# Gated-delta-rule periods: a separate semaphore and a later place for the SiLU of the output gate, and a new position for the intra-chunk attention step on the vector queue

A Trainium2 kernel in raw Bass, reviewed for correctness before it was run.

## The reference

~~~python
import jax, jax.numpy as jnp
from jax import lax
import numpy as np
D_MODEL = 1024
BATCH = 1
SEQ = 512
DEPTH = 2
HEAD_DIM = 64
ATTN_HEADS = (D_MODEL // 2) // HEAD_DIM
ATTN_KV_HEADS = ATTN_HEADS // 4
WINDOW = 128
ATTN_BLOCK = 128
ROPE_THETA = 10000.0
CONV_CH = D_MODEL // 2
CONV_WIDTH = 3
Q_W = ATTN_HEADS * HEAD_DIM
KV_W = ATTN_KV_HEADS * HEAD_DIM
EVEN_IN_W = Q_W + 2 * KV_W + 3 * CONV_CH
EVEN_MIX_W = Q_W + CONV_CH
DN_HEAD_DIM = 128
DN_HEADS = D_MODEL // DN_HEAD_DIM
DN_W = DN_HEADS * DN_HEAD_DIM
DN_CONV_WIDTH = 4
DN_CHUNK = 64
ODD_IN_W = 4 * DN_W + 2 * DN_HEADS
D_FF = -(-8 * D_MODEL // (3 * 256)) * 256
EPS = 1e-6
N_EVEN = (DEPTH + 1) // 2
N_ODD = DEPTH // 2
kernel_name = 'hybrid_swa_shortconv_gdn_block'
def rms_norm(x, g):
    xf = x.astype(jnp.float32)
    y = xf * lax.rsqrt(jnp.mean(xf * xf, axis=-1, keepdims=True) + EPS) * g.astype(jnp.float32)
    return y.astype(x.dtype)
def l2_norm(x):
    return x * lax.rsqrt(jnp.sum(x * x, axis=-1, keepdims=True) + EPS)
def rope_tables(seq_len):
    inv_freq = ROPE_THETA ** (-jnp.arange(0, HEAD_DIM, 2, dtype=jnp.float32) / HEAD_DIM)
    ang = jnp.arange(seq_len, dtype=jnp.float32)[:, None] * inv_freq[None, :]
    return jnp.cos(ang), jnp.sin(ang)
def apply_rope(x, cos, sin):
    xf = x.astype(jnp.float32)
    half = HEAD_DIM // 2
    x1, x2 = xf[..., :half], xf[..., half:]
    c, s = cos[None, :, None, :], sin[None, :, None, :]
    return jnp.concatenate([x1 * c - x2 * s, x2 * c + x1 * s], axis=-1).astype(x.dtype)
def causal_depthwise_conv(u, w):
    width, ch = w.shape
    return lax.conv_general_dilated(
        u, w[:, None, :].astype(u.dtype), window_strides=(1,), padding=[(width - 1, 0)],
        dimension_numbers=('NWC', 'WIO', 'NWC'), feature_group_count=ch)
def sliding_window_attention(q, k, v, sinks):
    bsz, t, h, d = q.shape
    kvh = k.shape[2]
    grp = h // kvh
    nb = t // ATTN_BLOCK
    qb = q.reshape(bsz, nb, ATTN_BLOCK, kvh, grp, d)
    def band(z):
        pad = jnp.zeros((bsz, ATTN_BLOCK, kvh, d), z.dtype)
        zp = jnp.concatenate([pad, z], axis=1).reshape(bsz, nb + 1, ATTN_BLOCK, kvh, d)
        return jnp.concatenate([zp[:, :-1], zp[:, 1:]], axis=2)
    kb, vb = band(k), band(v)
    s = jnp.einsum('bnqkgd,bnskd->bnkgqs', qb, kb,
                   preferred_element_type=jnp.float32) * (d ** -0.5)
    blk = jnp.arange(nb)[:, None] * ATTN_BLOCK
    q_pos = blk + jnp.arange(ATTN_BLOCK)[None, :]
    k_pos = blk - ATTN_BLOCK + jnp.arange(2 * ATTN_BLOCK)[None, :]
    diff = q_pos[:, :, None] - k_pos[:, None, :]
    valid = (diff >= 0) & (diff < WINDOW) & (k_pos[:, None, :] >= 0)
    s = jnp.where(valid[None, :, None, None], s, -jnp.inf)
    sink = jnp.broadcast_to(sinks.astype(jnp.float32).reshape(kvh, grp)[None, None, :, :, None, None],
                            s.shape[:-1] + (1,))
    p = jax.nn.softmax(jnp.concatenate([s, sink], axis=-1), axis=-1)[..., :-1]
    o = jnp.einsum('bnkgqs,bnskd->bnqkgd', p.astype(v.dtype), vb)
    return o.reshape(bsz, t, h * d)
def attn_conv_mixer(h, w_in, q_gain, k_gain, sinks, conv_w, w_out, cos, sin):
    bsz, t, _ = h.shape
    proj = h @ w_in
    q, k, v, gate_b, gate_c, xin = jnp.split(
        proj, np.cumsum([Q_W, KV_W, KV_W, CONV_CH, CONV_CH]).tolist(), axis=-1)
    q = apply_rope(rms_norm(q.reshape(bsz, t, ATTN_HEADS, HEAD_DIM), q_gain), cos, sin)
    k = apply_rope(rms_norm(k.reshape(bsz, t, ATTN_KV_HEADS, HEAD_DIM), k_gain), cos, sin)
    v = v.reshape(bsz, t, ATTN_KV_HEADS, HEAD_DIM)
    y_attn = sliding_window_attention(q, k, v, sinks)
    y_conv = gate_b * causal_depthwise_conv(gate_c * xin, conv_w)
    return jnp.concatenate([y_attn, y_conv], axis=-1) @ w_out
def chunk_gated_delta_rule(q, k, v, beta, g):
    bsz, t, h, dk = q.shape
    dv = v.shape[-1]
    n = t // DN_CHUNK
    def chunks(z):
        return z.reshape(bsz, n, DN_CHUNK, h, -1).transpose(0, 1, 3, 2, 4)
    q, k, v = chunks(q), chunks(k), chunks(v)
    beta = chunks(beta[..., None])[..., 0]
    gc = jnp.cumsum(chunks(g[..., None])[..., 0], axis=-1)
    idx = jnp.arange(DN_CHUNK)
    lower = idx[:, None] >= idx[None, :]
    strict = idx[:, None] > idx[None, :]
    gamma = jnp.exp(jnp.where(lower, gc[..., :, None] - gc[..., None, :], -jnp.inf))
    kb = k * beta[..., None]
    a_mat = jnp.where(strict, jnp.einsum('bnhcd,bnhsd->bnhcs', kb, k) * gamma, 0.0)
    m_mat = a_mat + jnp.eye(DN_CHUNK, dtype=a_mat.dtype)
    rhs = jnp.concatenate([v * beta[..., None], kb * jnp.exp(gc)[..., None]], axis=-1)
    sol = lax.linalg.triangular_solve(m_mat, rhs, left_side=True, lower=True, unit_diagonal=True)
    u, w = sol[..., :dv], sol[..., dv:]
    attn_intra = jnp.einsum('bnhcd,bnhsd->bnhcs', q, k) * gamma
    q_dec = q * jnp.exp(gc)[..., None]
    k_dec = k * jnp.exp(gc[..., -1:] - gc)[..., None]
    chunk_decay = jnp.exp(gc[..., -1])
    def step(state, xs):
        qd, kd, u_i, w_i, a_i, dec = xs
        v_new = u_i - jnp.einsum('bhcd,bhde->bhce', w_i, state)
        o = jnp.einsum('bhcd,bhde->bhce', qd, state) + jnp.einsum('bhcs,bhse->bhce', a_i, v_new)
        state = state * dec[..., None, None] + jnp.einsum('bhcd,bhce->bhde', kd, v_new)
        return state, o
    xs = tuple(jnp.moveaxis(z, 1, 0) for z in (q_dec, k_dec, u, w, attn_intra, chunk_decay))
    s0 = jnp.zeros((bsz, h, dk, dv), jnp.float32)
    _, o = lax.scan(step, s0, xs)
    return o.transpose(1, 0, 3, 2, 4).reshape(bsz, t, h, dv)
def gated_deltanet_mixer(h, w_in, conv_w, a_log, dt_bias, o_gain, w_out):
    bsz, t, _ = h.shape
    proj = h @ w_in
    qkv, z, b_logit, a_logit = jnp.split(
        proj, [3 * DN_W, 4 * DN_W, 4 * DN_W + DN_HEADS], axis=-1)
    qkv = jax.nn.silu(causal_depthwise_conv(qkv, conv_w)).astype(jnp.float32)
    q, k, v = jnp.split(qkv, 3, axis=-1)
    q = l2_norm(q.reshape(bsz, t, DN_HEADS, DN_HEAD_DIM)) * (DN_HEAD_DIM ** -0.5)
    k = l2_norm(k.reshape(bsz, t, DN_HEADS, DN_HEAD_DIM))
    v = v.reshape(bsz, t, DN_HEADS, DN_HEAD_DIM)
    beta = jax.nn.sigmoid(b_logit.astype(jnp.float32))
    g = -jnp.exp(a_log.astype(jnp.float32)) * jax.nn.softplus(
        a_logit.astype(jnp.float32) + dt_bias.astype(jnp.float32))
    o = chunk_gated_delta_rule(q, k, v, beta, g)
    zf = z.reshape(bsz, t, DN_HEADS, DN_HEAD_DIM).astype(jnp.float32)
    o = rms_norm(o, o_gain) * jax.nn.silu(zf)
    return o.reshape(bsz, t, DN_W).astype(h.dtype) @ w_out
def swiglu_ffn(h, w_gate_up, w_down):
    gate, up = jnp.split(h @ w_gate_up, 2, axis=-1)
    return (jax.nn.silu(gate) * up) @ w_down
def setup_inputs(seed: int = 0) -> dict:
    key = jax.random.key(seed)
    ks = jax.random.split(key, 20)
    nrm = lambda k_, shape, scale: jax.random.normal(k_, shape, jnp.float32) * scale
    dt = jnp.exp(jax.random.uniform(ks[12], (N_ODD, DN_HEADS), jnp.float32,
                                    np.log(1e-3), np.log(1e-1)))
    return {
        'x': nrm(ks[0], (BATCH, SEQ, D_MODEL), 1.0),
        'even_norm': 1.0 + nrm(ks[1], (N_EVEN, D_MODEL), 0.02),
        'even_w_in': nrm(ks[2], (N_EVEN, D_MODEL, EVEN_IN_W), D_MODEL ** -0.5),
        'even_q_gain': 1.0 + nrm(ks[3], (N_EVEN, HEAD_DIM), 0.02),
        'even_k_gain': 1.0 + nrm(ks[4], (N_EVEN, HEAD_DIM), 0.02),
        'even_sinks': nrm(ks[5], (N_EVEN, ATTN_HEADS), 0.5),
        'even_conv_w': nrm(ks[6], (N_EVEN, CONV_WIDTH, CONV_CH), CONV_WIDTH ** -0.5),
        'even_w_out': nrm(ks[7], (N_EVEN, EVEN_MIX_W, D_MODEL), EVEN_MIX_W ** -0.5),
        'odd_norm': 1.0 + nrm(ks[8], (N_ODD, D_MODEL), 0.02),
        'odd_w_in': nrm(ks[9], (N_ODD, D_MODEL, ODD_IN_W), D_MODEL ** -0.5),
        'odd_conv_w': nrm(ks[10], (N_ODD, DN_CONV_WIDTH, 3 * DN_W), DN_CONV_WIDTH ** -0.5),
        'odd_a_log': jnp.log(jax.random.uniform(ks[11], (N_ODD, DN_HEADS), jnp.float32, 1.0, 16.0)),
        'odd_dt_bias': dt + jnp.log(-jnp.expm1(-dt)),
        'odd_o_gain': 1.0 + nrm(ks[13], (N_ODD, DN_HEAD_DIM), 0.02),
        'odd_w_out': nrm(ks[14], (N_ODD, DN_W, D_MODEL), DN_W ** -0.5),
        'ffn_norm': 1.0 + nrm(ks[15], (DEPTH, D_MODEL), 0.02),
        'ffn_w_gate_up': nrm(ks[16], (DEPTH, D_MODEL, 2 * D_FF), D_MODEL ** -0.5),
        'ffn_w_down': nrm(ks[17], (DEPTH, D_FF, D_MODEL), D_FF ** -0.5),
    }
def reference(x, even_norm, even_w_in, even_q_gain, even_k_gain, even_sinks, even_conv_w,
              even_w_out, odd_norm, odd_w_in, odd_conv_w, odd_a_log, odd_dt_bias, odd_o_gain,
              odd_w_out, ffn_norm, ffn_w_gate_up, ffn_w_down):
    cos, sin = rope_tables(x.shape[1])
    for layer in range(DEPTH):
        i = layer // 2
        if layer % 2 == 0:
            x = x + attn_conv_mixer(rms_norm(x, even_norm[i]), even_w_in[i], even_q_gain[i],
                                    even_k_gain[i], even_sinks[i], even_conv_w[i],
                                    even_w_out[i], cos, sin)
        else:
            x = x + gated_deltanet_mixer(rms_norm(x, odd_norm[i]), odd_w_in[i], odd_conv_w[i],
                                         odd_a_log[i], odd_dt_bias[i], odd_o_gain[i],
                                         odd_w_out[i])
        x = x + swiglu_ffn(rms_norm(x, ffn_norm[layer]), ffn_w_gate_up[layer], ffn_w_down[layer])
    return x
_drawn_inputs = setup_inputs
def setup_inputs(seed=0):
    import zlib
    import numpy as np
    out = dict(_drawn_inputs(seed))
    spreads = {}
    factors = {'even_q_gain': 8.0,
     'even_k_gain': 8.0,
     'even_sinks': 64.0,
     'odd_norm': 4.319,
     'odd_o_gain': 17.691,
     'ffn_norm': 2.963}
    for name, (base, spread) in spreads.items():
        noise = np.random.default_rng([zlib.crc32(name.encode()), seed]).standard_normal(out[name].shape)
        drawn = base * np.exp(spread * noise) if base else spread * noise
        out[name] = __import__('jax').numpy.asarray(drawn.astype(out[name].dtype))
    for name, factor in factors.items():
        out[name] = (out[name] * factor).astype(out[name].dtype)
    return out
~~~

## The kernel before

This version passed the check below.

Parts that the change does not touch are left out, as marked.

~~~python
from contextlib import ExitStack
import numpy as np
import concourse.bass as bass
from concourse import mybir
F32 = mybir.dt.float32
F32R = mybir.dt.float32r
U32 = mybir.dt.uint32
ALU = mybir.AluOpType
ACT = mybir.ActivationFunctionType
AX = mybir.AxisListType
P = 128
T = 512
D = 1024
KT = D // P
DN_HEADS = 8
HEAD = 64
NB = T // P
FF = 2816
FT = FF // P
FH = FT // 2
UW = P
EPS = 1e-6
RING = 4
SLOT = FH * UW
NEG = -1e30
IN0_UNITS, OUT_UNITS, GU_UNITS, DOWN_UNITS, IN1_UNITS, LATE_UNITS = 18, 8, 44, 16, 32, 4
EARLY = 5
LATE = DN_HEADS - EARLY
# ... lines 29 to 34 left out
U_LATE = U_OUT1 + OUT_UNITS
U_GU1 = U_LATE + LATE_UNITS
U_DOWN1 = U_GU1 + GU_UNITS
U_END = U_DOWN1 + DOWN_UNITS
# ... lines 39 to 41 left out
E_DOWN0 = E_GU0 + 44
E_IN1 = E_DOWN0 + 8
E_OUT1 = E_IN1 + 32
E_LATE = E_OUT1 + 8
E_GU1 = E_LATE + 8
E_DOWN1 = E_GU1 + 44
K_ONES, K_EPS, K_N = 0, P, P + 1
C_ID, C_UP, C_LOW = 0, P, 2 * P
# ... lines 50 to 57 left out
R_GAIN = 0
R_QG = 32
R_KG = 33
R_SINK = 34
R_CONV0 = 42
R_ALOG = 54
R_DT = 62
R_OG = 70
R_HEAD = 71
R_BA = R_HEAD + 96
R_N = R_BA + 128
H_TAP, H_G, H_GC, H_BETA, H_NBETA, H_N = 0, 12, 16, 20, 24, 28
class Steps:
    def __init__(self, sem, names):
        self.sem = sem
# ... lines 73 to 75 left out
def trunk(nc, xT, params, kept, consts0, consts1, w_in0, w_out0, w_gu0, w_down0, w_in1, w_early1,
          w_late1, w_gu1, w_down1, outT):
    with ExitStack() as ctx:
        def sb(name, shape, dt=F32):
            return ctx.enter_context(nc.sbuf_tensor(name, shape, dt))
        def sem(name):
            return ctx.enter_context(nc.semaphore(name))
# ... lines 83 to 94 left out
        def sb0(name, shape, dt=F32):
            return l0.enter_context(nc.sbuf_tensor(name, shape, dt))
# ... lines 97 to 121 left out
        act_hi = lf.enter_context(nc.sbuf_tensor("act_hi", [P, FT, T], F32R))
        act_lo = lf.enter_context(nc.sbuf_tensor("act_lo", [P, FT, T], F32R))
        gs = lf.enter_context(nc.sbuf_tensor("gs", [P, 2, T], F32))
        us = lf.enter_context(nc.sbuf_tensor("us", [P, 2, T], F32))
# ... lines 126 to 144 left out
        W = sb("W", [P, 2, 2, P])
        WT = sb("WT", [P, 2, P])
        M = sb("M", [P, 2, 2, P])
        R = sb("R", [P, 2, 2, P])
        V = sb("V", [P, 2, 2, P])
        Y = sb("Y", [P, 2, P])
        XT = sb("XT", [P, 2, NB, P])
        S = sb("S", [P, P])
# ... lines 153 to 157 left out
        HP = sb("HP", [P, DN_HEADS, H_N])
        ors = sb("ors", [P, T])
        osq, og = sq[:, 0, :], sq[:, 1, :]
        dno = sb("dno", [P, KT, T])
        ba = gam[0:16].rearrange("p c n -> p (c n)")
        bt = sb("bt", [P, NB, 16])
        esum = sb("esum", [P, 8])
        sm = sb("sm", [P, 8, NB, 8])
        bank = [ctx.enter_context(nc.psum_tensor(f"bank{i}", [P, T], F32)) for i in range(8)]
# ... lines 167 to 190 left out
        squared = sem("squared")
        added = Steps(sem("added"), "zero t0 t1 t2 t3 t4 t5 t6 t7")
        norm_sum = sem("norm_sum")
        rstd_log = sem("rstd_log")
# ... lines 195 to 198 left out
        hd_sum = sem("hd_sum")
        hd_norm = Steps(sem("hd_norm"), "log rsqrt")
        hd_gain = sem("hd_gain")
        hd_rot = sem("hd_rot")
        hd_cos = sem("hd_cos")
        hd_rope = Steps(sem("hd_rope"), "sin sum")
        v_turned = sem("v_turned")
        v_tok = sem("v_tok")
        nsink_ready = sem("nsink_ready")
        scored = sem("scored")
        sm_max = Steps(sem("sm_max"), "join max neg gap")
        sm_exp = Steps(sem("sm_exp"), "e0 e1 e2 e3 sink")
        sm_den = Steps(sem("sm_den"), "sum recip")
        sm_div = sem("sm_div")
        turned = sem("turned")
        sm_mask = Steps(sem("sm_mask"), "cur prev")
        pv_done = sem("pv_done")
        y_copied = sem("y_copied")
        cc_tap = sem("cc_tap")
        cc_vec = Steps(sem("cc_vec"), "tap1 tap2")
        cc_scale = sem("cc_scale")
        pad0 = sem("pad0")
        silu_g = sem("silu_g")
        gated = sem("gated")
        act_hi_ready = sem("act_hi_ready")
        act_lo_ready = sem("act_lo_ready")
        gt_x = sem("gt_x")
        gt_x_used = sem("gt_x_used")
        gt_pe = Steps(sem("gt_pe"), "turned cum")
        gt_vec = Steps(sem("gt_vec"), "scaled copied taps plus1 beta beta_h nbeta_h z nabs relu "
                                      "softplus g g_h gc_h")
        gt_act = Steps(sem("gt_act"), "ea ebeta eabs log")
        zeroed = sem("zeroed")
        ones_ready = sem("ones_ready")
        fetched = sem("fetched")
        tap0 = Steps(sem("tap0"), "q k v")
        taps = Steps(sem("taps"), "q1 q2 q3 k1 k2 k3 v1 v2 v3")
        silu = Steps(sem("silu"), "z q k v")
        pr_pe = Steps(sem("pr_pe"), "sumq sumk rows gram turnA qk turnK turnV")
        pr_vec = Steps(sem("pr_vec"), "kn qn d0 d1 d2 d3 gap A0 A1 A2 A3 W WT m M R att kdec bv dec beta")
        pr_act = Steps(sem("pr_act"), "sqq hiq sqk hik lnq rsq lnk rsk eR gam")
        pr_pool = Steps(sem("pr_pool"), "loq lok gamL gamU v V kd qd")
        iv_pe = Steps(sem("iv_pe"), "Y1 Z1 Y2 T1 Z2 Y3 T2 Z3 Y4 T3 Z4 Y5 T4 Z5 Y6 T5 Z6 T6")
        iv_vec = Steps(sem("iv_vec"), "Y1 M1 R1 Y2 V1 M2 R2 Y3 V2 M3 R3 Y4 V3 M4 R4 Y5 V4 M5 R5 Y6 V5 "
                                      "M6 XB XA")
        sc_pe = Steps(sem("sc_pe"), "v0 o0 k1 v1 o1 k2 v2 o2 k3 v3 o3 sum")
        sc_vec = Steps(sem("sc_vec"), "vn0 S0 r1 vn1 S1 r2 vn2 S2 r3 vn3 gain out")
        sc_act = Steps(sem("sc_act"), "sq log rs")
        block = ctx.enter_context(nc.Block())
        def step(eng, of, n, name):
            if not isinstance(n, int) or n >= 0:
                eng.wait_ge(of.sem, of.after(n, name))
        def many(eng, s, n):
            if not isinstance(n, int) or n > 0:
                eng.wait_ge(s, n)
        def pairs(ap):
            return ap.rearrange("p (q n) -> p q n", n=P)
        def flat(ap):
            return ap.rearrange("p c n -> p (c n)")
        @block.sync
        def _(sp):
            def load(unit0, rounds, src, kt):
                if not (isinstance(rounds, int) and unit0 + RING * rounds < RING):
                    sp.wait_ge(w_lo_ready, unit0 - RING + 1 + RING * rounds)
                slot = unit0 % RING
                sp.dma_start(raw[:, slot, 0:kt * UW], src).then_inc(unit_loaded[slot], 16)
            def phase(unit0, w, kt, rounds):
                with sp.Fori(0, rounds) as i:
                    for n in range(RING):
                        load(unit0 + n, i, w[4 * i + n], kt)
            for n in range(IN0_UNITS):
                if n < 4:
                    sp.dma_start(flat(x[:, 2 * n:2 * n + 2, :]), xT[:, 2 * T * n:2 * T * (n + 1)]
# ... lines 272 to 284 left out
        def _(pe):
            def unit_ap(w, unit0):
                return w[:, unit0 % 2, :].rearrange("p (k n) -> p k n", n=UW)
            def hi_passes(dst, unit0, src_hi, src_lo, ks, first, each=None):
                w = unit_ap(w_hi, unit0)
                for n, k in enumerate(ks):
                    if each:
                        each(n)
                    pe.matmul(dst, w[:, k, :], src_hi[:, k, :], start=first and n == 0, stop=False)
                    pe.matmul(dst, w[:, k, :], src_lo[:, k, :], start=False, stop=False)
            def lo_passes(dst, unit0, src_hi, ks, last):
                w = unit_ap(w_lo, unit0)
                for n, k in enumerate(ks):
                    mm = pe.matmul(dst, w[:, k, :], src_hi[:, k, :], start=False,
                                   stop=last and n == len(ks) - 1)
                return mm
            def project(dst, unit0, rounds, ks=range(KT), src_hi=mov_hi, src_lo=mov_lo, first=True,
# ... lines 302 to 387 left out
            def ffn(u_gu, e_gu, u_down, e_down, z, fill, blk0):
                def gate_up(unit0, rounds, e_at, first=False):
                    for t in range(4):
                        if not first:
                            pe.wait_ge(taken, e_at + t + 1)
                        elif t < 2:
# ... lines 394 to 430 left out
            def project_quarter(n, j):
                tile, part = divmod(j, 4)
                dst = bank[tile % 2][:]
                if part == 0:
                    if not isinstance(n, int) or n or tile != 1:
                        pe.wait_ge(taken, E_IN1 - 1 + tile + 4 * n)
                    pe.wait_ge(w_hi_ready, U_IN1 + tile + 1 + 4 * n)
                if part < 3:
                    ks = (range(0, 3), range(3, 6), range(6, 8))[part]
                    hi_passes(dst, U_IN1 + tile, mov_hi, mov_lo, ks, first=part == 0,
                              each=(lambda _, k0=ks[0]: pe.wait_ge(lo_ready, 8 * 3 + k0 + len(ks)))
                              if isinstance(n, int) and n == 0 and tile == 0 else None)
                else:
                    pe.wait_ge(w_lo_ready, U_IN1 + tile + 1 + 4 * n)
# ... lines 445 to 559 left out
            def late_project():
                for b in range(LATE_UNITS):
                    unit = U_LATE + b
                    pe.wait_ge(w_hi_ready, unit + 1)
                    for t in range(2):
                        wh, wl = (unit_ap(w, unit)[:, LATE * t:LATE * (t + 1)] for w in (w_hi, w_lo))
                        pe.wait_ge(taken, E_LATE + 2 * b + t - 1)
                        for k in range(LATE):
                            if unit == U_LATE and t == 0:
                                pe.wait_ge(lo_ready, 8 * 4 + EARLY + k + 1)
                            pe.matmul(bank[t][:], wh[:, k, :], mov_hi[:, EARLY + k, :], start=k == 0, stop=False)
# ... lines 571 to 577 left out
            def period(n, par, proj, prep, inv, scan):
                other = 1 - par
                for j in range(16):
                    if proj:
                        project_quarter(n, j)
                        if isinstance(n, int) and n == 0 and j in GATES_AT:
                            (gate_project, gate_turn, gate_cumsum)[GATES_AT.index(j)]()
                    else:
                        for m, piece in EARLY_STEPS.get((n, j), ()):
                            early_piece(m, piece)
                    if prep and j == 1:
                        prep_sums(n - 1)
                    if inv:
# ... lines 591 to 596 left out
                    if scan:
                        if j in SCAN_K:
                            scan_k(n - 3, other, SCAN_K.index(j) + 1)
                        if j in SCAN_V:
                            scan_v(n - 3, other, SCAN_V.index(j))
                        if j in SCAN_O:
                            scan_o(n - 3, other, SCAN_O.index(j))
                        if j == 13:
                            scan_sum(n - 3)
                    if prep:
                        if j == 4:
                            prep_rows(n - 1, other)
                        if j == 6:
                            prep_gram(n - 1, other)
                        if j == 9:
                            prep_turn_a(n - 1)
                        if j == 12:
                            prep_qk(n - 1, other)
                        if j == 13:
                            prep_turn_kv(n - 1, other, 1)
                        if j == 14:
                            prep_turn_kv(n - 1, other, 2)
            all_periods(pe, period)
            late_project()
            ffn(U_GU1, E_GU1, U_DOWN1, E_DOWN1, 3, 5, 11)
        @block.vector
        def _(dve):
            def gain_col(z, m):
                return prm[:, bass.ds(R_GAIN + 8 * z + m, 1)]
            def lo_of_x(count, lo, hi, xm, gain):
                dve.wait_ge(hi_ready, count)
# ... lines 628 to 754 left out
            def ffn(u_gu, e_gu, u_down, e_down, z, blk0, nz, fill):
# ... lines 756 to 774 left out
                with dve.Fori(0, 10) as i:
                    block_(u_gu + 4 + 4 * i, blk0 + 1 + i,
                           lambda a, t: a[:, bass.ds(2 * i + (2 + t), 1), :].rearrange("p a n -> p (a n)"),
                           e_gu + 4 + 4 * i)
                with dve.Fori(0, 4) as i:
                    for m in range(2):
                        at = bass.ds(2 * i + m, 1)
                        xm = x[:, at, :].rearrange("p a n -> p (a n)")
                        residual(xm, bank[m][:], u_down + 2 * m + 2 + 4 * i)
                        if nz is not None:
                            lo_of_x(8 * fill + m + 1 + 2 * i,
                                    mov_lo[:, at, :].rearrange("p a n -> p (a n)"),
# ... lines 787 to 795 left out
            for k in range(KT):
                many(dve, gt_x_used, k - 1)
                dve.wait_ge(taken, E_IN1)
                dve.tensor_scalar((gam, gamL)[k % 2][:].rearrange("p c n -> p (c n)"), x[:, k, :],
                                  gain_col(2, k), None, ALU.mult).then_inc(gt_x, 1)
# ... lines 801 to 835 left out
            def take(n, tile):
                dve.wait_ge(passes, U_IN1 + tile + 1 + 4 * n)
                src = bank[tile % 2][:]
                if tile < 3:
                    step(dve, taps, n - 1, ("q3", "k3", "v3")[tile])
                    if isinstance(n, int) and n == 0:
                        dve.wait_ge(zeroed, 3)
                    dst = u[:, tile, 3:T + 3]
                else:
                    dst = dno[:, bass.ds(n, 1), :].rearrange("p a n -> p (a n)")
                dve.tensor_tensor(dst, src, rstd[:], ALU.mult).then_inc(taken, 1)
            def conv_tap(n, par, part, j):
# ... lines 848 to 882 left out
            def diag(lvl):
                return over_chunks(c_(C1_DIAG + P * (lvl - 1), 1), 2)
            def prep_att(n, par):
                step(dve, sc_pe, n - 2, "o3")
                step(dve, pr_pe, n, "qk")
# ... lines 888 to 922 left out
                step(dve, iv_pe, n, f"Z{lvl}")
                inv(dve.tensor_tensor(M[:, par], pairs(bank[2][:, 2 * P:]), M[:, par], ALU.add))
                step(dve, iv_vec, n, f"M{lvl}")
                if lvl < 6:
                    inv(dve.tensor_tensor(R[:, par], M[:, par], diag(lvl + 1), ALU.mult))
                else:
                    step(dve, sc_pe, n - 2, "o3")
                    inv(dve.tensor_tensor(xt(par, 1), M[:, par], over_chunks(upper[1], 2), ALU.mult))
            def inv_v(n, par, lvl):
                step(dve, iv_pe, n, f"T{lvl}")
                dst, mask = (V[:, par], diag(lvl + 1)) if lvl < 6 else (xt(par, 0), over_chunks(upper[1], 2))
                inv(dve.tensor_tensor(dst, pairs(bank[3][:, 0:2 * P]), mask, ALU.mult))
            def scan(ins):
                ins.then_inc(sc_vec.sem, 1)
            def scan_r(n, par, c):
                step(dve, sc_pe, n, f"k{c}")
                step(dve, sc_pe, n, f"v{c - 1}")
                step(dve, pr_vec, n, "beta")
                scan(dve.scalar_tensor_tensor(out=R1[:], in0=bank[6][:, 0:P],
                                              scalar=betab[:, par, c:c + 1], in1=bv[:, par, c, :],
                                              op0=ALU.mult, op1=ALU.add))
            def scan_vn(n, par, c):
                step(dve, sc_pe, n, f"v{c}")
                step(dve, sc_pe, n - 1 if c == 0 else n, "o3" if c == 0 else f"o{c - 1}")
                scan(dve.tensor_copy(vn[:], bank[6][:, P:2 * P]))
            def scan_s(n, par, c):
                step(dve, sc_pe, n, f"o{c}")
                if c == 0:
                    scan(dve.tensor_copy(S[:], bank[6][:, 2 * P:3 * P]))
                else:
                    scan(dve.scalar_tensor_tensor(out=S[:], in0=S[:], scalar=decb[:, par, c:c + 1],
                                                  in1=bank[6][:, 2 * P:3 * P], op0=ALU.mult,
                                                  op1=ALU.add))
            def scan_gain(n):
                step(dve, sc_act, n, "sq")
                step(dve, silu, n + 1, "z")
                step(dve, sc_vec, n - 1, "out")
                z = dno[:, bass.ds(n, 1), :].rearrange("p a n -> p (a n)")
                scan(dve.scalar_tensor_tensor(out=og, in0=bank[7][:], scalar=prm[:, R_OG:R_OG + 1],
                                              in1=z, op0=ALU.mult, op1=ALU.mult))
            def scan_out(n):
                step(dve, sc_act, n, "rs")
                step(dve, sc_vec, n, "gain")
                z = dno[:, bass.ds(n, 1), :].rearrange("p a n -> p (a n)")
                scan(dve.tensor_tensor(z, og, ors[:], ALU.mult))
            def period(n, par, proj_, prep_, inv, scan_):
                other = 1 - par
                if isinstance(n, int) and n == 0:
                    take(0, 0)
                    gate_cumsum()
                if proj_:
                    step(dve, taps, n - 2, "v3")
                    step(dve, pr_vec, n - 2, "beta")
                    dve.tensor_copy(hp[:, par, :], HP[:, bass.ds(n, 1), :].rearrange("p a n -> p (a n)")
                                    ).then_inc(fetched, 1)
                for j in range(16):
                    if not proj_ and (n, j) in EARLY_TAKEN:
                        m = EARLY_TAKEN[n, j]
                        residual(x[:, m, :], bank[m % 2][:], U_OUT1 + m + 1)
                    if inv:
                        if j in INV_Y:
                            inv_y(n - 2, par, INV_Y.index(j) + 1)
                        if j in INV_Z:
                            inv_x(n - 2, par, INV_Z.index(j) + 1)
                        if j in INV_T:
                            inv_v(n - 2, par, INV_T.index(j) + 1)
                    if scan_:
                        if j in SCAN_K:
                            scan_r(n - 3, other, SCAN_K.index(j) + 1)
                        if j in SCAN_V:
                            scan_vn(n - 3, other, SCAN_V.index(j))
                        if j in SCAN_O and j != SCAN_O[3]:
                            scan_s(n - 3, other, SCAN_O.index(j))
                        if j == 12:
                            scan_gain(n - 3)
                    if prep_:
                        if j == 3:
                            prep_norms(n - 1, other)
                        if j == 4:
                            prep_gaps(n - 1, other)
                        if j == 5:
                            prep_gap(n - 1)
                        if j == 7:
                            prep_a(n - 1, other)
                        if j == 10:
                            prep_w(n - 1, other)
                        if j == 11:
                            prep_m(n - 1, other)
                        if j == 13:
                            prep_att(n - 1, other)
                        if j == 14:
                            prep_k(n - 1, other)
                        if j == 15:
                            prep_v(n - 1, other)
                    if proj_ and j % 4 == 3 and not (isinstance(n, int) and n == 0 and j == 3):
                        take(n, j // 4)
                    if proj_ and j in TAPS:
                        conv_tap(n, par, *TAPS[j])
                if scan_:
                    scan_out(n - 3)
                if not proj_:
                    if n == 10:
                        residual(x[:, 7, :], bank[1][:], U_OUT1 + 8)
                    fill_from(4, n - 3, dno, n - 3)
            all_periods(dve, period)
            for m in range(KT):
                b, t = divmod(m, 2)
                if t == 0:
                    dve.wait_ge(late_half, b + 1)
                    dve.tensor_tensor(x[:, m, :], bank[t][:], x[:, m, :], ALU.add).then_inc(taken, 1)
                else:
                    residual(x[:, m, :], bank[t][:], U_LATE + b + 1)
                if 0 < m < KT - 1:
                    late_square(m - 1)
            for m in range(KT):
                if m == 5:
                    late_square(KT - 2)
                lo_of_x(8 * 5 + m + 1, mov_lo[:, m, :], mov_hi[:, m, :], x[:, m, :], gain_col(3, m))
            late_square(KT - 1)
            ffn(U_GU1, E_GU1, U_DOWN1, E_DOWN1, 3, 11, None, None)
        @block.scalar
        def _(act):
            def exp_table():
                act.preload_act_table_set("natural_log_exp_and_others")
            def silu_table():
# ... lines 1048 to 1051 left out
            def split(unit0, rounds=0):
                act.wait_ge(unit_loaded[unit0 % RING], 16 * (unit0 // RING + 1) + 16 * rounds)
                if not (isinstance(rounds, int) and unit0 + RING * rounds < 2):
                    act.wait_ge(passes, unit0 - 1 + RING * rounds)
                n = unit_tiles(unit0 + RING * rounds if isinstance(rounds, int) else unit0) * UW
                act.activation(w_hi[:, unit0 % 2, 0:n], raw[:, unit0 % RING, 0:n],
                               ACT.Copy).then_inc(w_hi_ready, 1)
            def round_x(hi, xm, gain):
                act.activation(hi, xm, ACT.Copy, scale=gain).then_inc(hi_ready, 1)
            def gain_col(z, m):
                return prm[:, bass.ds(R_GAIN + 8 * z + m, 1)]
            def fill_from(src, k):
                act.activation(mov_hi[:, k, :], src[:, k, :], ACT.Copy).then_inc(hi_ready, 1)
# ... lines 1065 to 1116 left out
            for n in range(18):
# ... lines 1118 to 1127 left out
                if 8 <= n < 16:
                    softmax_exp(n - 8)
                if n >= 12 and (n - 11) % 2 == 1:
                    b = (n - 12) // 2
                    act.wait_ge(pv_done, 2 * b + 2)
# ... lines 1133 to 1162 left out
            def ffn(u_gu, e_gu, u_down, e_down, blk0, nz):
                def block_(unit0, rounds, blk, at, e_at, first=False):
                    for t in range(2):
                        if not first or t:
                            split(unit0 + t + 2, rounds)
                        act.wait_ge(taken, e_at + t + 1)
                        act.activation(gs[:, t, :], gs[:, t, :], ACT.Silu).then_inc(silu_g, 1)
                    for t in range(2):
                        split(unit0 + t + 4, rounds)
                        act.wait_ge(gated, 2 * blk + t + 1)
                        act.activation(at(t), us[:, t, :], ACT.Copy).then_inc(act_hi_ready, 1)
                def down_(unit0, rounds, at, e_at, m_at):
                    for m in range(2):
# ... lines 1176 to 1178 left out
                        xm = x[:, at(m), :].rearrange("p a n -> p (a n)")
                        if nz is not None:
                            sq_free(nz, m_at + m, 2)
                        act.wait_ge(taken, e_at + m + 1)
# ... lines 1183 to 1191 left out
                with act.Fori(0, 9) as i:
                    block_(u_gu + 4, i, blk0 + 1 + i,
                           lambda t: act_hi[:, bass.ds(2 * i + (2 + t), 1), :].rearrange("p a n -> p (a n)"),
                           e_gu + 4 + 4 * i)
                block_(u_gu + 40, 0, blk0 + 10, lambda t: act_hi[:, 20 + t, :], e_gu + 40)
                with act.Fori(0, 3) as i:
                    down_(u_down, i, lambda m: bass.ds(2 * i + m, 1), e_down + 2 * i, 2 * i)
                down_(u_down + 12, 0, lambda m: bass.ds(6 + m, 1), e_down + 6, 6)
                if nz is not None:
                    exp_table()
                    rstd_of(nz)
# ... lines 1203 to 1213 left out
            def first_tap1(n, par, part):
                act.wait_ge(fetched, n + 1)
                act.wait_ge(taken, E_IN1 + part + 1 + 4 * n)
                step(act, pr_pe, n - 2, "turnV")
                step(act, pr_pool, n - 2, "qd")
                act.activation(qkv[:, par, part, :], u[:, part, 0:T], ACT.Copy,
                               scale=hp[:, par, H_TAP + 4 * part:H_TAP + 4 * part + 1]
                               ).then_inc(tap0.sem, 1)
            def prep(ins):
                ins.then_inc(pr_act.sem, 1)
            def prep_squares(n, par):
                step(act, silu, n, "k")
                step(act, pr_vec, n - 1, "qn")
                for part in range(2):
                    for dst in (nsq, nsq_hi):
                        prep(act.activation(dst[:, part, :], qkv[:, par, part, :], ACT.Square))
            def prep_norms(n):
                for part, name in ((0, "q"), (1, "k")):
                    step(act, pr_pe, n, "sum" + name)
                    prep(act.activation(nrs[:, part, :], bank[5 - part][:], ACT.Ln, bias=eps_col))
                    step(act, pr_act, n, "ln" + name)
                    prep(act.activation(nrs[:, part, :], nrs[:, part, :], ACT.Exp, scale=-0.5))
            def prep_decays(n):
                step(act, pr_vec, n, "d3")
                step(act, pr_pool, n - 1, "qd")
                step(act, pr_vec, n - 1, "dec")
                prep(act.activation(eR[:], bank[4][:], ACT.Exp))
                step(act, pr_vec, n, "gap")
                prep(act.activation(flat(gam[:]), flat(gam[:]), ACT.Exp))
            def scan_square(n):
                step(act, sc_pe, n, "o3")
                step(act, sc_pe, n - 1, "sum")
                act.activation(osq, bank[7][:], ACT.Square).then_inc(sc_act.sem, 1)
            def scan_norm(n):
                step(act, sc_pe, n, "sum")
                step(act, sc_vec, n - 1, "out")
                act.activation(ors[:], bank[6][:], ACT.Ln, bias=eps_col,
                               scale=1.0 / P).then_inc(sc_act.sem, 1)
                step(act, sc_act, n, "log")
                act.activation(ors[:], ors[:], ACT.Exp, scale=-0.5).then_inc(sc_act.sem, 1)
            def period(n, par, proj_, prep_, inv, scan_):
                other = 1 - par
                if prep_:
                    prep_norms(n - 1)
                if proj_:
                    split(U_IN1 + 2, n)
                    first_tap1(n, par, 0)
                if not proj_ and n == DN_HEADS:
                    act.wait_ge(passes, U_OUT1)
                    for k in range(EARLY):
                        step(act, sc_vec, k, "out")
                        fill_from(dno, k)
                if prep_:
                    prep_decays(n - 1)
                if not proj_:
                    for m in EARLY_SPLITS[n][0]:
                        split(U_OUT1 + m + 2)
                if proj_:
                    split(U_IN1 + 3, n)
                    first_tap1(n, par, 1)
                if proj_:
                    split(U_IN1 + 4, n)
                    first_tap1(n, par, 2)
                if scan_:
                    scan_square(n - 3)
                    scan_norm(n - 3)
                if proj_ or prep_:
                    silu_table()
                    if isinstance(n, int) and n == 0:
                        act.nop().then_inc(silu.sem, 1)
                    else:
                        act.wait_ge(taken, E_IN1 + 4 * n)
                        z = dno[:, bass.ds(n - 1, 1), :].rearrange("p a n -> p (a n)")
                        act.activation(z, z, ACT.Silu).then_inc(silu.sem, 1)
                    if proj_:
                        for part, name in enumerate("qkv"):
                            step(act, taps, n, name + "3")
                            act.activation(qkv[:, par, part, :], qkv[:, par, part, :],
                                           ACT.Silu).then_inc(silu.sem, 1)
                            if name == "k":
                                prep_squares(n, par)
                        split(U_IN1 + 5, n)
                    exp_table()
                if not proj_:
                    step(act, sc_vec, n - 3, "out")
                    fill_from(dno, n - 3)
                    for m in EARLY_SPLITS[n][1]:
                        split(U_OUT1 + m + 2)
            act.wait_ge(passes, U_IN1)
            act.activation(ones_r[:], ones, ACT.Copy).then_inc(ones_ready, 1)
            all_periods(act, period)
            for m in range(KT):
                if m % 2 == 0 and m < KT - 2:
                    split(U_LATE + m // 2 + 2)
                if m < KT - 1:
                    act.wait_ge(taken, E_LATE + m + 1)
                    sq_free(3, m)
                    square_x(m % 4, x[:, m, :])
            next_input(3, E_LATE, U_GU1)
            ffn(U_GU1, E_GU1, U_DOWN1, E_DOWN1, 11, None)
            act.wait_ge(out_done, 16 * KT)
        @block.gpsimd
        def _(pool):
            def add_squares(z):
                many(pool, norm_sum, z)
                pool.memset(sqsum[:], 0.0).then_inc(added.sem, 1)
            def add_square(z, slot, m_abs):
                pool.wait_ge(squared, 8 * z + m_abs + 1)
                pool.wait_ge(added.sem, 9 * z + 1 + m_abs)
                pool.tensor_tensor(sqsum[:], sqsum[:], sq[:, slot, :], ALU.add).then_inc(added.sem, 1)
            def split(unit0, rounds=0):
                pool.wait_ge(w_hi_ready, unit0 + 1 + RING * rounds)
                n = unit_tiles(unit0 + RING * rounds if isinstance(rounds, int) else unit0) * UW
                pool.tensor_tensor(w_lo[:, unit0 % 2, 0:n], raw[:, unit0 % RING, 0:n],
                                   w_hi[:, unit0 % 2, 0:n].bitcast(F32),
                                   ALU.subtract).then_inc(w_lo_ready, 1)
            split(0)
            add_squares(0)
# ... lines 1332 to 1361 left out
            def ffn(u_gu, u_down, nz):
                def down_(unit0, rounds, m_at):
                    for m in range(2):
                        for half in range(2):
                            if unit0 + 2 * m + half + 2 < U_END:
                                split(unit0 + 2 * m + half + 2, rounds)
                        if nz is not None:
                            add_square(nz, m, m_at + m)
                for t in range(4):
                    split(u_gu + t + 2)
                if nz is not None:
                    add_squares(nz)
                with pool.Fori(0, 9) as i:
# ... lines 1375 to 1402 left out
            def prep_decayed(n, par):
# ... lines 1404 to 1407 left out
                prep(pool.tensor_tensor(qd[:, par, :], qkv[:, par, 0, :], eR[:], ALU.mult))
            def period(n, par, proj_, prep_, inv, scan_):
                other = 1 - par
                if proj_:
                    split(U_IN1 + 2, n)
                elif n == DN_HEADS:
                    for k in range(EARLY):
                        pool.wait_ge(hi_ready, 8 * 4 + k + 1)
                        pool.tensor_tensor(mov_lo[:, k, :], dno[:, k, :], mov_hi[:, k, :].bitcast(F32),
                                           ALU.subtract).then_inc(lo_ready, 1)
                if prep_:
                    prep_masks(n - 1)
                if proj_:
                    split(U_IN1 + 3, n)
                else:
                    for m in EARLY_SPLITS[n][0]:
                        split(U_OUT1 + m + 2)
                if prep_:
                    prep_v(n - 1, other)
                if proj_:
                    split(U_IN1 + 4, n)
                if prep_:
                    prep_decayed(n - 1, other)
                if proj_:
                    prep_los(n)
# ... lines 1433 to 1441 left out
def unit_tiles(unit):
    if U_OUT1 <= unit < U_GU1:
        return EARLY if unit < U_LATE else 2 * LATE
    return FH if U_DOWN0 <= unit < U_IN1 or U_DOWN1 <= unit else KT
MIX_ORDER = [4, 5, 6, 7, 0, 1, 2, 3]
INV_Y = (0, 2, 5, 7, 9, 11)
INV_Z = (1, 4, 6, 8, 10, 13)
INV_T = (2, 5, 7, 9, 11, 15)
SCAN_V = (0, 4, 7, 10)
SCAN_O = (1, 5, 8, 11)
SCAN_K = (3, 6, 9)
EARLY_PIECES = ((range(0, 2), ()), (range(2, 4), ()), (range(4, 5), range(0, 2)), ((), range(2, 5)))
EARLY_AT = ([(8, j) for j in range(7, 16)] + [(9, j) for j in range(0, 12)]
            + [(10, j) for j in (0, 1, 3, 4, 5, 7, 8, 9, 11, 14, 14)])
EARLY_STEPS = {at: [divmod(n, 4) for n, a in enumerate(EARLY_AT) if a == at] for at in EARLY_AT}
EARLY_TAKEN = {(EARLY_AT[4 * m + 4]): m for m in range(7)}
EARLY_SPLITS = {8: ((0,), (1,)), 9: ((2, 3, 4), ()), 10: ((5, 6), (7,))}
GATES_AT = (1, 5, 9)
TAPS = {5: (0, 1), 6: (0, 2), 7: (0, 3), 8: (1, 1), 9: (1, 2), 10: (1, 3), 12: (2, 1), 13: (2, 2), 14: (2, 3)}
# ... lines 1461 to 1509 left out
def kernel(**inputs):
# ... lines 1511 to 1532 left out
    params = np.concatenate([
        cols(a["even_norm"][0]), cols(a["ffn_norm"][0]), cols(a["odd_norm"][0]), cols(a["ffn_norm"][1]),
        np.tile(a["even_q_gain"][0], 2)[:, None], np.tile(a["even_k_gain"][0], 2)[:, None],
# ... lines 1536 to 1555 left out
    for name, v in arrays.items():
        arrays[name] = np.ascontiguousarray(v)
        aps.append(nc.dram_tensor(name, v.shape, F32, kind="ExternalInput").ap())
    outT = nc.dram_tensor("outT", (KT, P, T), F32, kind="ExternalOutput").ap()
# ... lines 1560 to 1563 left out
~~~

## The change

The change tightens the order of work inside one head period of the odd layer. On the scalar engine, the SiLU of the previous head's z gate moves behind the SiLUs of q and k and behind the squares, so the next head's norm chain starts sooner. It gets its own semaphore `silu_z`, which also removes the placeholder `nop` of the first period. On the vector engine, `prep_att` moves to the front of slot 13, so it no longer waits behind the last inversion level of another head.

~~~diff
--- before.py
+++ after.py
@@ -232,9 +232,10 @@
         ones_ready = sem("ones_ready")
         fetched = sem("fetched")
         tap0 = Steps(sem("tap0"), "q k v")
         taps = Steps(sem("taps"), "q1 q2 q3 k1 k2 k3 v1 v2 v3")
-        silu = Steps(sem("silu"), "z q k v")
+        silu = Steps(sem("silu"), "q k v")
+        silu_z = sem("silu_z")
         pr_pe = Steps(sem("pr_pe"), "sumq sumk rows gram turnA qk turnK turnV")
         pr_vec = Steps(sem("pr_vec"), "kn qn d0 d1 d2 d3 gap A0 A1 A2 A3 W WT m M R att kdec bv dec beta")
         pr_act = Steps(sem("pr_act"), "sqq hiq sqk hik lnq rsq lnk rsk eR gam")
         pr_pool = Steps(sem("pr_pool"), "loq lok gamL gamU v V kd qd")
@@ -954,9 +955,9 @@
                                                   in1=bank[6][:, 2 * P:3 * P], op0=ALU.mult,
                                                   op1=ALU.add))
             def scan_gain(n):
                 step(dve, sc_act, n, "sq")
-                step(dve, silu, n + 1, "z")
+                dve.wait_ge(silu_z, n + 1)
                 step(dve, sc_vec, n - 1, "out")
                 z = dno[:, bass.ds(n, 1), :].rearrange("p a n -> p (a n)")
                 scan(dve.scalar_tensor_tensor(out=og, in0=bank[7][:], scalar=prm[:, R_OG:R_OG + 1],
                                               in1=z, op0=ALU.mult, op1=ALU.mult))
@@ -975,8 +976,10 @@
                     step(dve, pr_vec, n - 2, "beta")
                     dve.tensor_copy(hp[:, par, :], HP[:, bass.ds(n, 1), :].rearrange("p a n -> p (a n)")
                                     ).then_inc(fetched, 1)
                 for j in range(16):
+                    if prep_ and j == 13:
+                        prep_att(n - 1, other)
                     if not proj_ and (n, j) in EARLY_TAKEN:
                         m = EARLY_TAKEN[n, j]
                         residual(x[:, m, :], bank[m % 2][:], U_OUT1 + m + 1)
                     if inv:
@@ -1007,10 +1010,8 @@
                         if j == 10:
                             prep_w(n - 1, other)
                         if j == 11:
                             prep_m(n - 1, other)
-                        if j == 13:
-                            prep_att(n - 1, other)
                         if j == 14:
                             prep_k(n - 1, other)
                         if j == 15:
                             prep_v(n - 1, other)
@@ -1250,8 +1251,13 @@
                 act.activation(ors[:], bank[6][:], ACT.Ln, bias=eps_col,
                                scale=1.0 / P).then_inc(sc_act.sem, 1)
                 step(act, sc_act, n, "log")
                 act.activation(ors[:], ors[:], ACT.Exp, scale=-0.5).then_inc(sc_act.sem, 1)
+            def silu_of_z(n):
+                if not isinstance(n, int) or n >= 0:
+                    act.wait_ge(taken, E_IN1 + 4 * n + 4)
+                    z = dno[:, bass.ds(n, 1), :].rearrange("p a n -> p (a n)")
+                    act.activation(z, z, ACT.Silu).then_inc(silu_z, 1)
             def period(n, par, proj_, prep_, inv, scan_):
                 other = 1 - par
                 if prep_:
                     prep_norms(n - 1)
@@ -1278,22 +1284,20 @@
                     scan_square(n - 3)
                     scan_norm(n - 3)
                 if proj_ or prep_:
                     silu_table()
-                    if isinstance(n, int) and n == 0:
-                        act.nop().then_inc(silu.sem, 1)
-                    else:
-                        act.wait_ge(taken, E_IN1 + 4 * n)
-                        z = dno[:, bass.ds(n - 1, 1), :].rearrange("p a n -> p (a n)")
-                        act.activation(z, z, ACT.Silu).then_inc(silu.sem, 1)
                     if proj_:
                         for part, name in enumerate("qkv"):
+                            if name == "v":
+                                silu_of_z(n - 1)
                             step(act, taps, n, name + "3")
                             act.activation(qkv[:, par, part, :], qkv[:, par, part, :],
                                            ACT.Silu).then_inc(silu.sem, 1)
                             if name == "k":
                                 prep_squares(n, par)
                         split(U_IN1 + 5, n)
+                    else:
+                        silu_of_z(n - 1)
                     exp_table()
                 if not proj_:
                     step(act, sc_vec, n - 3, "out")
                     fill_from(dno, n - 3)
~~~

## The check

The check is the build for the chip, then a run in the instruction-level simulator with its race detector on. The run must end, and the outputs must be finite and agree with the reference within bounds. The ways it can end:

A. it passes
B. a data race: two accesses to the same memory (SBUF, PSUM or DRAM) that nothing orders, a PSUM bank conflict among them
C. a semaphore race: a wait that different increments can meet, or an increment or clear that is not ordered with a wait and can change what the wait sees
D. deadlock or hang: instructions wait on each other for ever, whether the build finds the cycle, the simulator stops, or the run times out
E. NaN or inf turns up in an output or on the way
F. wrong values: finite, but they differ from the reference by more than the check allows
G. a read of memory that was never written or still holds another tile's data, or an access out of bounds
H. the build refuses the kernel: no space, an operand or instruction that the hardware rules do not allow, or a check of the builder such as low-precision accumulation
I. the chip stops the program with an error

## The review, before the run

**Counts of `silu`.** The steps shrink from four names to three, and the increments shrink with them. The `nop` of period 0 and the z activation no longer touch `silu.sem`, which leaves q, k and v in every projecting period. The wait in `prep_squares`, `step(act, silu, n, "k")`, becomes 3n+2, which the k activation of head n meets. Waits in lines not shown go through the same names. A leftover `"z"` would fail when the kernel is built, but the only consumer of the SiLU'd gate is `scan_gain`, and that was changed.

**Counts of `silu_z`.** `silu_of_z(n - 1)` is skipped in period 0, where its argument is the integer -1. It runs in periods 1 to 7 inside the `qkv` loop and in period 8 through the `else`. That gives eight increments, with z of head m supplying count m+1. `scan_gain(m)` waits `silu_z, n + 1`, so m+1, in period m+3. For m=7 it waits for 8 in period 10, and the increment came in period 8. Only the scalar queue increments it, in order.

**Gate buffer `dno[:, m]`.** The vector engine writes it in `take(m, 3)`, which brings `taken` to E_IN1+4m+4. `silu_of_z(m)` waits for exactly that number, as before (old form: E_IN1+4n for head n-1). `scan_gain` reads after `silu_z`, and `scan_out` writes after `step(dve, sc_vec, n, "gain")`. `fill_from` waits for `"out"`. The chain is closed.

**Lost transitive order on the scalar queue.** The q and k SiLUs no longer sit behind the `taken` wait for z. `first_tap1(n, par, 0)`, earlier in the same period, already waits `taken` ≥ E_IN1+1+4n, which is larger. The z wait therefore cannot block newly either, so at its later position this wait adds no cycle. Waiters on q or k never touch z. Waiters on v now see z done as well.

**Activation tables.** The z SiLU stays between `silu_table()` and `exp_table()` in both branches.

**`prep_att` before `inv_x(n-2, par, 6)`.** This place deserves the least trust, because its body and the tensor-engine code are partly hidden. In slot 13 the only vector work it overtakes is the level-6 `inv_x`; `EARLY_TAKEN` has (8,11) and (8,15) but no slot 13.

- Deadlock: it waits for `o3` of head n-3 (tensor slot 11) and for `qk` of head n-1 (tensor slot 12). Z6 is issued in slot 13, so neither wait can depend on M6 or XB. Work the tensor queue needs up to slot 12 (R5, M5, vn3, `take(n, 1)`) comes from vector slots at or before 11.
- Waits it might have borrowed: `inv_x` waited for Z6, for M6 and for an older `o3`. `prep_att` carries its own `qk` and `o3` waits, and `o3` of head n-3 protects the same-parity attention buffer. Masks come from the pool before slot 7 or 13 uses them.
- Order others might have inferred: a wait on `att` no longer implies M6 or XB. The consumers of those results should use `iv_vec`, whose sequence M6, XB, XA is unchanged.
- PSUM: inversion reads bank 2 columns 2P onward and bank 3. The Trainium skill's page "PSUM — Partial Sum Buffer" forbids two engines on one bank and quadrant together. The attention product covers four 128-column blocks, which suggests a prep bank; the `qk` wait stands before the read. Releasing that bank sooner only helps its next writer.
- `pr_vec` order: R in slot 11, att in 13, kdec in 14 is unchanged.

**Symbolic trips.** `n - 1` inside `bass.ds` and affine wait values were already in use. Counts such as 3n+k already occur with `tap0`.

**Numerics and resources.** The visible arithmetic, shapes and dtypes are the same. One more semaphore is added; the visible list is far below 256.

Chances: A 0.91, B 0.03, C 0.01, D 0.02, E 0.005, F 0.01, G 0.005, H 0.01, I 0.00.

Forecast: A.

## The result

The version passed the check.

## Which parts matter

Each of these was run through the same check:

- the change without its part at lines 1282 to 1296 (from `if isinstance(n, int) and n == 0:`) of the kernel before: failed with a data race ("RaceCondition: Single-core race (core 0) / READ(qkv) without proper synchronization with prior op WRITE(qkv) which is Activation instruction #275, but this READ is only synchronized with Activation instructions through #274. / Prior Instruction I-6830 : ACT Activation wait:S[taps]>=6 out=[dt.float32@qkv_set+512:[[3072, 128], [1, 512]]] in=[dt.float32@qkv_set+512:[[3072, 128], [1, 512]], 0, 1, 0] func=ActivationFunctionType.Silu  update:S[silu]++1")

## Why

**The `silu` counts.** This is the part a run decides. The list is now `Steps(sem("silu"), "q k v")`, and each projecting period gives `silu.sem` exactly three increments, all from the loop over `"qkv"`. In `prep_squares`, `step(act, silu, n, "k")` comes to 3n+2, which only the k activation of head n can complete. `Steps.after` is not printed; this reading of it fits the count in the tool message below.

The run without the scalar hunk kept the old four increments beside the new list of three names. For head 0 the `nop` makes 1, q makes 2 and k makes 3. The wait for k is then 0·3+2 = 2, which q already meets. The tool reported a READ of `qkv` not ordered after the SiLU with `wait:S[taps]>=6`. In `"q1 q2 q3 k1 k2 k3 v1 v2 v3"` the sixth name is `k3`, so that activation is the k SiLU of head 0, and its offset of 512 is part 1. The message does not print the reader; `prep_squares`, whose wait is one short, fits. That run also had no increment of `silu_z`, so `scan_gain` could not have been met either, but the race was reported first.

**The `silu_z` counts.** `silu_of_z(n - 1)` gives nothing in period 0, seven increments in periods 1 to 7 and one in period 8 through the `else`: eight in all. `dve.wait_ge(silu_z, n + 1)` asks at most for 8, for head 7 in period 10. Leaving out the `else` branch would stop the count at 7, and the vector queue would wait for ever (not run).

**The gate in `dno`.** `take` makes four increments per head, and tile 3 of head m brings `taken` to E_IN1+4m+4. `silu_of_z` waits for that number, `scan_gain` waits for the SiLU, and `scan_out` waits for `"gain"`. In a projecting period n the z wait is E_IN1+4n, below the E_IN1+1+4n that `first_tap1` has already passed, so the z wait at its new place cannot hold up the queue.

**Tables.** Both calls of `silu_of_z` lie between `silu_table()` and `exp_table()`.

**`prep_att` at the front of slot 13.** In that slot it overtakes only the level-6 `inv_x`. Its visible waits are its own: `o3` of head n-3, due on the tensor queue in slot 11, and `qk` of head n-1, due in slot 12. By `INV_Z`, Z6 belongs to slot 13 (the tensor queue's own lines for it are left out), so no cycle through M6 or XB is visible. The order of `pr_vec` stays R in slot 11, att in 13, kdec in 14. Had the block gone to the front of slot 11, ahead of `prep_m`, att would have been counted ahead of R, and waits on that list could pass for the wrong work (not run).

**Not settled.** No run isolates the `prep_att` move or the `scan_gain` line. The rest of `prep_att` and the bank it reads are left out above, so for them only the whole pass speaks. Nothing shown tells whether the kernel became faster.

## On a chip

The Trainium skill's page "ScalarE: Activation LUTs" says that an activation missing from the active table set raises no fault and writes smooth wrong results; it adds that a pass of the compiler back end normally prevents this by a load before every activation that needs one. Nothing shown tells whether the simulator models such a miss; what the code itself shows is that the moved SiLU lies between `silu_table()` and `exp_table()`. No run on a chip is shown, and the gain in time is likewise open.

## The review in hindsight

The forecast was right. The step that decided it was the first paragraph: "The steps shrink from four names to three, and the increments shrink with them", with the k wait worked out as 3n+2. The run without the scalar hunk shows that this was a place where the parts of the change depend on each other, and that a surplus increment there turns into a race on `qkv`.

The count of eight for `silu_z`, with the `else` branch for head 7, and the comparison of E_IN1+4n with E_IN1+1+4n answered the hang suspicions about the SiLU of z.

Some statements went beyond what is printed: "A leftover `"z"` would fail when the kernel is built" depends on `Steps.after`, which is left out above and which no run tests. The claim that `o3` "protects the same-parity attention buffer" is likewise an inference. The review did name `prep_att` as the least trusted place and said that its body was partly hidden; the pass agrees with it there but does not prove the reasons given.

## What to carry to other kernels

When a list of named steps on one semaphore loses an entry, recount the increments of every trip against the new period of the count. A surplus increment lets the waits counted after it pass early, by one step more for each trip that repeats it; here the check reported it as a data race on the buffer. When a step gets a semaphore of its own, list the trips that increment it, the first and last special cases included, and compare the total with the largest wait.
